# A change to a kernel

A Trainium2 kernel in raw Bass. Each change is traced through the code before it is run; then its result is given, and at the end why.

## The inputs

From the reference program:

~~~python
D_MODEL = 1024
BATCH = 1
SEQ = 256
DEPTH = 1
GRID_W = 64
CTX_LEN = 256
ATT_HEADS = 16
ATT_KV_HEADS = 4
ATT_HEAD_DIM = 64
ATT_GROUP = ATT_HEADS // ATT_KV_HEADS
WINDOW = 128
ATT_BLOCK = 128
ROPE_BASE = 10000.0
ATT_SCALE = ATT_HEAD_DIM ** -0.5
ML_HEADS = 4
ML_QK_DIM = 128
ML_V_DIM = 256
ML_CHUNK = 128
D_FF = 2816
CONV_W = 3
EPS = 1e-6
NEG_INF = -1e30
ATT_Q_W = ATT_HEADS * ATT_HEAD_DIM
ATT_KV_W = ATT_KV_HEADS * ATT_HEAD_DIM
ML_QK_W = ML_HEADS * ML_QK_DIM
ML_V_W = ML_HEADS * ML_V_DIM
ML_GATE_W = 2 * 2 * ML_HEADS
IN_SPLITS = (ATT_Q_W, ATT_KV_W, ATT_KV_W, ML_QK_W, ML_QK_W, ML_V_W, ML_V_W, ML_GATE_W, D_MODEL, D_MODEL)
IN_W = ATT_Q_W + 2 * ATT_KV_W + 2 * ML_QK_W + 2 * ML_V_W + ML_GATE_W + 2 * D_MODEL
DEPTH_2 = 2
HEAD_DIM = 64
H_FOX = 8
H_SB = 8
N_HEADS = H_FOX + H_SB
MIX_WIDTH = N_HEADS * HEAD_DIM
ATTN_IN = 3 * MIX_WIDTH + H_FOX
CONV_WIDTH = D_MODEL
CONV_K = 3
FFN_CONV_K = 3
Q_BLOCK = 128
N_ATTN = (DEPTH_2 + 1) // 2
def setup_inputs(seed=0):
    out = dict(first_inputs(seed))
    for name, value in second_inputs(seed + 1).items():
        if name != "x":
            out[name + "_2"] = value
    return out
def setup_inputs(seed=0):
    import zlib
    import numpy as np
    out = dict(_drawn_inputs(seed))
    spreads = {}
    factors = {'norm1_w': 8.0,
     'q_norm_w': 8.0,
     'k_norm_w': 8.0,
     'attn_sink': 8.0,
     'ml_norm_w': 25.28,
     'norm2_w': 7.335,
     'conv_b': 7.72,
     'attn_norm_2': 2.929,
     'fox_q_gain_2': 23.746,
     'fox_k_gain_2': 8.0,
     'sb_q_gain_2': 39.201,
     'sb_k_gain_2': 35.077,
     'conv_norm_2': 8.0,
     'ffn_norm_2': 8.0}
    for name, (base, spread) in spreads.items():
        noise = np.random.default_rng([zlib.crc32(name.encode()), seed]).standard_normal(out[name].shape)
        drawn = base * np.exp(spread * noise) if base else spread * noise
        out[name] = jnp.asarray(drawn.astype(out[name].dtype))
    for name, factor in factors.items():
        out[name] = (out[name] * factor).astype(out[name].dtype)
    return out
~~~

## The kernel

This version passes the check below. Parts that the changes do not touch are left out, as marked.

~~~python
import concourse.bass as bass
from concourse import mybir
from contextlib import ExitStack
import numpy as np
P = 128
D = 1024
KC = D // P
T = 256
HD = 64
FF = 2816
NF = FF // P
RING = 6
NEG = -1e30
EPS = 1e-6
W_IN_JOBS = (["mk"] * 4 + ["mq"] * 4 + ["mv"] * 4 + ["ak"] * 2 + ["mv"] * 4 + ["av"] * 2 + ["aq"] * 8 + ["mo"] * 8
             + ["ga"] * 8 + ["gm"] * 8)
S_BRANCH = len(W_IN_JOBS)
S_FFN1 = S_BRANCH + 3 * KC
S_ATT2 = S_FFN1 + 3 * NF
S_OUT2 = S_ATT2 + 24
S_FFN2 = S_OUT2 + KC
S_CONV = S_FFN2 + 3 * NF
S_FFN3 = S_CONV + 4 * KC
S_END = S_FFN3 + 3 * NF
MOD_FIRST = 2 * KC
# ... lines 26 to 46 left out
STREAM += [("w", s) for s in range(S_BRANCH, S_END)]
RAW_OF_W = {s: r for r, (kind, s) in enumerate(STREAM) if kind == "w"}
RAW_OF_MOD = {n: r for r, (kind, n) in enumerate(STREAM) if kind == "mod"}
# ... lines 50 to 56 stand in the diff
    late = n - held_of(first) + 1
    if i <= late:
        return first + (0 if i == 0 else (ups + 1) * i - 1) + j
    return first + (ups + 1) * late - 1 + ups + ups * (i - late - 1) + j
# ... lines 61 to 64 left out
FFN_LOOPS = (NF - held_of(S_FFN1) - 2) // 2
# ... lines 66 to 81 left out
PC = {}
# ... lines 83 to 86 left out
    PC[_name] = (_at, _at + _w)
    _at += _w
N_PARAMS = _at
# ... lines 90 to 92 left out
A_END = A_WORK + 3584
# ... lines 94 to 96 left out
def build(nc, xc_d, ccol_d, params_d, const_d, const1_d, const2_d, wgate_d, wf_d, stream_d, out_d):
# ... lines 98 to 100 left out
    with ctx:
# ... lines 102 to 106 left out
        whi = sb("whi", [P, RING, 1024], f32r)
        wlo = sb("wlo", [P, RING, 1024], f32r)
        X = sb("X", [P, KC, 2 * T])
        H = sb("H", [P, 4 * KC * T], f32r)
        Hh, Hl = (H[:, 2 * KC * T * i:2 * KC * T * (i + 1)].rearrange("p (k n) -> p k n", k=KC) for i in range(2))
        F = H[:, 0:2 * KC * T].rearrange("p (k h n) -> p k h n", k=KC, h=2)
        Fh, Fl = F[:, :, 0, :], F[:, :, 1, :]
# ... lines 114 to 116 left out
        AR = sb("arena", [P, A_END])
        K0 = sb("k0", [P, C_KEEP])
        KX = sb("kx", [P, C1_N])
        PR = sb("params", [P, N_PARAMS])
        MOD = sb("mod", [P, KC, 2, 2])
        MODB = sb("modb", [P, 4 * KC])
        SC = sb("sc", [P, 2 * KC])
        SM = sb("sm", [P, 352])
# ... lines 125 to 127 left out
        PS = ctx.enter_context(nc.psum_tensor("ps", [P, 8, 512], f32))
# ... lines 129 to 131 left out
        def pr(name, a=0, b=None, rows=slice(None)):
            lo, hi = PC[name]
            return PR[rows, lo + a:(hi if b is None else lo + b)]
        def ar(at, n, rows=slice(None)):
            return AR[rows, at:at + n]
# ... lines 137 to 150 left out
        n_v, n_y, n_t, n_r = (work[:, 512 * i:512 * i + 512] for i in range(4))
        h32 = work[:, 2048:3072].rearrange("p (s t) -> p s t", s=4)
# ... lines 153 to 167 left out
        sc2 = SM[:, 264:272]
        cwb = SM[:, 272:288].rearrange("p (s n) -> p s n", s=2)
# ... lines 170 to 174 left out
        b_scale = SM[:, 344:352]
# ... lines 176 to 189 left out
        blk_done = sem("blk_done")
        mod_used = sem("mod_used")
        mod_sum = sem("mod_sum")
        s_out = sem("out_written")
        def wait_raw(eng, r):
            eng.wait_ge(raw_in[r % RING], 16 * (r // RING + 1))
# ... lines 196 to 208 stand in the diff
            "tr_done", "av_done", "recip_bc", "t_ps", "gates2_ps", "fin_bc", "z_done", "r_done", "sbv_done", "fs_done",
            "ft_done", "fv_done", "sums_out")}
        block = ctx.enter_context(nc.Block())
        LOOPS = {f: FFN_LOOPS for f in FFN_STARTS}
        @block.sync
        def _(sp):
            def load(r, m=None):
# ... lines 216 to 225 left out
                src = stream_d[r] if m is None else stream_d[bass.ds(r + RING * m, 1)].rearrange("a p n -> p (a n)")
# ... lines 227 to 250 left out
        HU = [0, 16, 24, 32, 40, 48]
        @block.gpsimd
        def _(pool):
# ... lines 254 to 259 left out
            def rest(s, m=None):
                pool.wait_ge(hi_done, s + 1 if m is None else s + 1 + RING * m)
                slot, rslot = s % RING, RAW_OF_W[s] % RING
# ... lines 263 to 268 left out
            def x_unit(k):
                pool.tensor_tensor(sq[:, k, :], X[:, k, :], n_r, ALU.mult).then_inc(S["x_unit_pool"], 1)
# ... lines 271 to 308 left out
        for q, kind in enumerate(W_IN_JOBS):
# ... lines 310 to 315 left out
            else:
                bank = q if kind == "mk" else 0 if kind in ("mo", "gm") else len(_own) % 2
# ... lines 318 to 341 left out
            return u // 4, u % 2, (u // 2) % 2
        STEPS = 16
        SCORE_BANKS = [(1, 2), (3, 7)]
# ... lines 345 to 356 stand in the diff
        LAT_AT = [0, 256, 384, 512]
        def p_lat(h):
            return work[:, 768 * (h % 2):768 * (h % 2) + 768]
        def p_ctx(h):
            return work[:, 1536 + 1024 * (h % 2):2560 + 1024 * (h % 2)].rearrange("p (d n) -> p d n", d=2)
        a_P = [work[:, 512 * i:512 * i + 512] for i in range(3)] + [ar(A_QT, 512)]
        a_PT = [x.rearrange("p (h k q n) -> p h k q n", h=2, k=4, q=2) for x in (ar(A_MO, 2048), work[:, 1536:3584])]
        a_R = ar(A_QT + 512, T)
# ... lines 365 to 392 left out
        foxnm, foxsum, foxinv = SM[:, 292:308], SM[:, 308:324], SM[:, 324:340]
        FOX_Q = (slice(0, P), slice(P, P + T))
        def out_rows(n):
            if n >= 6:
                return [x[:, n - 5, :] for x in (Gh, Gl)]
            return [x[:, (n + 4) % KC, :] for x in (Gh, Gl)] if n < 4 else [x[:, n - 4, :] for x in (Fh, Fl)]
        tri = KX[:, C2_TRI:C2_TRI + 128]
        strict = KX[:, C2_MS:C2_MS + 384]
        spread2 = [Gl[0:40, k, :] for k in (0, 3)]
        head_rows = [Gh[0:40, 4, :], Gh[0:40, 5, :], Gl[0:40, 1, :], Gl[0:40, 2, :]]
        def fin_out(i):
# ... lines 404 to 414 stand in the diff
            def mm3(out, lh, ll, rh, rl, start, stop):
                pe.matmul(out, lh, rh, start=start, stop=False, skip_group_check=True)
                pe.matmul(out, lh, rl, start=False, stop=False, skip_group_check=True)
                return pe.matmul(out, ll, rh, start=False, stop=stop, skip_group_check=True)
            def w(s, k):
                return whi[:, s % RING, k * P:(k + 1) * P], wlo[:, s % RING, k * P:(k + 1) * P]
            def product_t(s, out, c0, n, norm=None, att=False):
                for k in range(KC):
                    if att:
# ... lines 424 to 430 stand in the diff
                    if norm is not None and norm >= LATE and k == KC - 3:
                        sumsq(norm, 0, KC - 2)
                if norm is not None and norm >= LATE:
                    sumsq(norm, KC - 2, KC)
            def product_halves(s, bank, norm=None):
                for k in range(KC):
                    if norm is not None:
                        pe.wait_ge(S["hl_done"], HU[norm] + k + 1)
                    wh_, wl_ = w(s, k)
                    pe.matmul(PS[:, bank, :], wh_, F[:, k, :, :].rearrange("p h n -> p (h n)"),
                              start=k == 0, stop=False, skip_group_check=True)
                    mm = pe.matmul(PS[:, bank, T:2 * T], wl_, Fh[:, k, :], start=False, stop=k == KC - 1,
                                   skip_group_check=True)
# ... lines 444 to 449 left out
            def product_n(s, width, k0, at, hi=Hh, lo=Hl):
                for c in range(D // width):
                    k = k0 + c
                    wide = min(width, 512)
                    for half in range(width // wide):
                        cols = slice(width * c + wide * half, width * c + wide * half + wide)
                        wh_, wl_ = whi[:, s % RING, cols], wlo[:, s % RING, cols]
                        for tt, (out, first) in at(half):
                            tok = slice(tt * P, tt * P + P)
                            pe.matmul(out, hi[:, k, tok], wh_, start=k == 0 and first, stop=False,
                                      skip_group_check=True)
                            pe.matmul(out, lo[:, k, tok], wh_, start=False, stop=False, skip_group_check=True)
                            mm = pe.matmul(out, hi[:, k, tok], wl_, start=False, stop=k == KC - 1,
                                           skip_group_check=True)
# ... lines 464 to 479 left out
            def sumsq(n, lo=0, hi=KC):
                for k in range(lo, hi):
                    pe.wait_ge(S["sq_ready"], 8 * n + k + 1)
                    mm = pe.matmul(ss_out(n), ones, sq[:, k, 0:T], start=k == 0, stop=k == KC - 1,
                                   skip_group_check=True)
                    if k == KC - 1:
                        mm.then_inc(S["ss_ready"], 1)
# ... lines 487 to 738 left out
            def att_recips(b):
                pe.wait_ge(S["recip"], b + 1)
                for qt in range(2):
                    for half in range(2):
                        u = 4 * b + 2 * qt + half
                        mm = pe.matmul(PS[HD * half:HD * half + HD, 6, T + P * qt:T + P * qt + P],
                                       rinv[:, u:u + 1].broadcast_to((P, HD)), ident, start=True, stop=True,
                                       skip_group_check=True)
# ... lines 747 to 788 left out
            def ffn(f, norm):
                nf = FFN_STARTS.index(f)
                base = DOWN[f]
                def step(i, m=None):
                    def v(n, per):
                        return n if m is None else n + per * m
                    for j in range(2):
                        s = up_block(f, 2, NF, i, j)
                        if (i, j) == (1, 1) and m is None:
                            pe.wait_ge(S["newton"], norm + 1)
                        pe.wait_ge(rest_done[0], v(REST_COUNT[s], 4))
                        if i >= 2 and j == (1 if f == S_FFN1 else 0):
                            pe.wait_ge(S["down_lo"], v(base + i - 1, 2))
                        elif i >= 2:
                            pe.wait_ge(S["conv"], v(4 * NF * nf + 4 * (i - 2) + 2 * j + 2, 8))
# ... lines 804 to 810 stand in the diff
                            pe.wait_ge(rest_done[1], v(REST_COUNT[s], 2))
                        else:
                            wait_rest(pe, s)
                        pe.wait_ge(S["down_lo"], v(base + i, 2))
# ... lines 815 to 817 left out
                with pe.Fori(0, LOOPS[f]) as m:
                    step(2, m)
                    step(3, m)
# ... lines 821 to 833 stand in the diff
                g, b = i // 4, i % 4
                pe.wait_ge(S["qk_sq"], 10 + i + 1)
                pe.wait_ge(S["evac_v"], v_before + 4)
# ... lines 837 to 887 left out
            def sb_later(h):
                pe.wait_ge(S["sb_sp"], 2 * h + 2)
                pe.wait_ge(S["sb_spm"], h + 1)
                bank = 2 + h % 2
                pe.matmul(PS[:, bank, 0:T], tri, sbS[h % 2][:, 0:T], start=True, stop=False, skip_group_check=True)
                pe.matmul(PS[:, bank, P:T], ones, sbS[h % 2][:, T:T + P], start=False, stop=True,
                          skip_group_check=True)
# ... lines 895 to 1036 left out
        def _(act):
# ... lines 1038 to 1054 left out
            act.wait_ge(S["c_clear"], 1)
            act.activation(c_cols[:, :, 0:2], c_raw.rearrange("p (k v) -> p k v", v=2), ACT.Silu)\
               .then_inc(S["silu_c"], 1)
            act.wait_ge(S["small"], 1)
            def squares(n):
                width = 2 * T if n == 0 else T
                for k in range(KC):
                    if n == 0:
                        if k % 2 == 0:
                            act.wait_ge(s_x[k // 2], 16)
                    else:
# ... lines 1066 to 1084 stand in the diff
            act.wait_ge(S["wg_clear"], 1)
            for d in range(2):
                for g in range(2):
                    at = 64 * g + 32 * d
                    act.activation(wg_raw.rearrange("p (k n) -> p k n", k=KC)[:, :, at:at + 4],
                                   wg_cols.rearrange("p (k n) -> p k n", k=KC)[:, :, 8 * d + 4 * g:8 * d + 4 * g + 4],
                                   ACT.Copy).then_inc(S["wg_put"], 1)
            act.wait_ge(S["wg_put"], 4)
            act.activation(wgh[:, :, :].rearrange("p k n -> p (k n)"), wg_raw, ACT.Copy).then_inc(S["wg_hi"], 1)
            rsqrt_start(0)
# ... lines 1095 to 1099 left out
            for k in range(KC):
                act.wait_ge(S["mod_ready"], k + 1)
                act.wait_ge(*((S["x_unit"], 1) if k == 0 else (S["x_unit_pool"], k)))
                for v in range(2):
                    u = 2 * k + v
                    act.activation(Hh[:, k, v * T:v * T + T], sq[:, k, v * T:v * T + T], ACT.Identity,
                                   bias=MOD[:, k, 0, v:v + 1], scale=SC[:, u:u + 1]).then_inc(S["hh_done"], 1)
# ... lines 1107 to 1110 left out
            def evac(q, split=True, upto=None):
                kind, bank = W_IN_JOBS[q], gp_bank[q]
# ... lines 1113 to 1171 left out
            for h in range(5):
                if h < 4:
# ... lines 1174 to 1178 left out
                    for d in range(2):
                        for c in range(2):
                            r = 32 * d + h
                            act.activation(p_ctx(h)[:, d, T * c:T * c + T], PS[:, 1, T * d:T * d + T], ACT.Exp,
                                           bias=uT[:, 2 + c, r:r + 1]).then_inc(S["ctx_exp"], 1)
# ... lines 1184 to 1230 left out
            for i in range(KC):
                act.wait_ge(S["att_out"], i + 1)
                act.activation(Hh[:, i, 0:T], attT[:, i, :], ACT.Copy).then_inc(S["t_hi"], 1)
            act.preload_act_table_set("sigmoid_and_others")
            act.activation(ar(A_V + 2048, 2048), ar(A_V + 2048, 2048), ACT.Sigmoid).then_inc(S["sig_done"], 1)
            for i in range(KC):
                act.wait_ge(S["mix_y"], 3 * i + 3)
                if 2 <= i < KC - 1:
                    act.wait_ge(blk_done, down_block(S_BRANCH, 2, KC, i - 2) + 1)
                act.activation(held_pair(S_BRANCH, KC, i)[0], PS[:, 4 + 2 * (i % 2), 0:T], ACT.Copy)\
                   .then_inc(S["down_hi"], 1)
                splits_upto(up_block(S_BRANCH, 2, KC, i, 1) + RING)
            splits_upto(S_FFN1 + 3)
# ... lines 1244 to 1261 stand in the diff
                splits_upto(f + 5)
                def step(i, m=None):
                    def v(n, per):
                        return n if m is None else n + per * m
                    def splits(s):
                        if m is None:
# ... lines 1268 to 1270 left out
                    slot = i % 2
                    for j in range(2):
                        tc = TC[slot][j]
                        act.wait_ge(blk_done, v(up_block(f, 2, NF, i, j) + 1, RING))
                        if i >= 2:
                            act.wait_ge(S["down_lo"], v(base + i - 1, 2))
# ... lines 1277 to 1290 stand in the diff
                    act.activation(gated, TC[slot][gate], ACT.Silu).then_inc(S["silu_done"], 1)
                    act.wait_ge(S["h_ff"], v(NF * nf + i + 1, 2))
                    if 2 <= i < NF - 2:
                        act.wait_ge(blk_done, v(down_block(f, 2, NF, i - 2) + 1, RING))
                    act.activation(held_pair(f, NF, i)[0], gated, ACT.Copy).then_inc(S["down_hi"], 1)
# ... lines 1296 to 1301 left out
                    step(3, m)
                nxt[0] += RING * LOOPS[f]
                for i in range(2 + 2 * LOOPS[f], NF):
# ... lines 1305 to 1311 stand in the diff
            act.preload_act_table_set("natural_log_exp_and_others")
            for k in range(KC):
                act.wait_ge(S["x_ready"], 8 + k + 1)
                act.activation(Vh[:, k, :], X[:, k, 0:T], ACT.Copy, scale=pr("anorm", k, k + 1)).then_inc(S["vh_done"], 1)
                act.activation(sq[:, k, 0:T], X[:, k, 0:T], ACT.Square).then_inc(S["sq_ready"], 1)
            splits_upto(S_ATT2 + RING)
            rsqrt_start(2)
            for u in range(KC):
                act.wait_ge(S["h32_done"], HU[2] + u + 1)
                act.activation(Fh[:, u, :], PS[:, 1 + u % 3, 0:T], ACT.Copy).then_inc(S["hh_done"], 1)
                if u % 2 == 1:
                    splits_upto(S_ATT2 + RING + u // 2)
            def row_rsqrt(g):
                act.wait_ge(S["st_done"], 10 + 4 * g + 4)
                y = PS[0:8, g % 2, T:2 * T]
                act.activation(y, PS[0:8, g % 2, 0:T], ACT.Ln, bias=epsc[0:8], scale=1.0 / HD)\
                   .then_inc(S["row_act"], 1)
                act.wait_ge(S["row_act"], 4 + 2 * g + 1)
                act.activation(y, y, ACT.Exp, scale=-0.5).then_inc(S["row_act"], 1)
            def heads_hi(g):
                act.wait_ge(S["rq_done"], 3 + g)
                act.activation(head_rows[g][0:8, :], PS[0:8, g % 2, T:2 * T], ACT.Copy).then_inc(S["heads_hi"], 1)
# ... lines 1334 to 1434 left out
        def _(dve):
            chain = [0]
            def link(ins):
                chain[0] += 1
                ins.then_inc(S["v_chain"], 1)
                dve.wait_ge(S["v_chain"], chain[0])
# ... lines 1441 to 1456 left out
            def newton(v, y, t, r, ss, scale, ready, wait_y):
                wait_y(1)
                link(dve.tensor_scalar(v, ss, scale, EPS, ALU.mult, ALU.add))
                wait_y(2)
                link(dve.scalar_tensor_tensor(t, v, -0.5, y, ALU.mult, ALU.mult))
                link(dve.tensor_tensor(t, t, y, ALU.mult))
                dve.scalar_tensor_tensor(r, t, 1.5, y, ALU.add, ALU.mult).then_inc(ready, 1)
            mods = [MOD_FIRST]
            def late_mods(upto):
                for n in range(mods[0], upto):
                    r, at = RAW_OF_MOD[n], n - MOD_FIRST
# ... lines 1468 to 1471 left out
            def first_norm():
                for k in range(0, KC, 2):
                    dve.wait_ge(S["sq_ready"], k + 2)
                    dve.tensor_tensor(sq[:, k, :], sq[:, k, :], sq[:, k + 1, :], ALU.add).then_inc(S["sq_sum"], 1)
# ... lines 1476 to 1487 left out
                dve.scalar_tensor_tensor(n_r, ss, 1.5, n_y, ALU.add, ALU.mult).then_inc(S["newton"], 1)
                dve.wait_ge(S["newton"], 1)
                dve.tensor_tensor(sq[:, 0, :], X[:, 0, :], n_r, ALU.mult).then_inc(S["x_unit"], 1)
                mod_finish(0)
                mod_copy(1)
                for k in range(KC):
# ... lines 1494 to 1504 left out
                    for v in range(2):
                        u = 2 * k + v
                        dve.wait_ge(S["hh_done"], u + 1)
                        dve.wait_ge(S["h32_done"], u + 1)
                        dve.tensor_tensor(Hl[:, k, v * T:v * T + T], PS[:, 5, T * v:T * v + T],
                                          Hh[:, k, v * T:v * T + T].bitcast(f32), ALU.subtract)\
                           .then_inc(S["hl_done"], 1)
                    if k + 1 < KC:
                        mod_finish(k + 1)
# ... lines 1514 to 1540 stand in the diff
            dve.wait_ge(S["gates_ps"], 1)
            dve.wait_ge(S["hl_done"], 16)
            dve.tensor_scalar(gt[0:GATE_P], PS[0:GATE_P, 4, :], pr("gateb", rows=slice(0, GATE_P)), None, ALU.add)\
               .then_inc(S["gate_add"], 1)
            link(dve.memset(on, 1.0))
            link(dve.memset(bb, 0.0))
            link(dve.memset(gg, 0.0))
            dve.wait_ge(S["gate_act"], 3)
            dve.wait_ge(S["gate_add"], 1)
            dve.wait_ge(S["evac_a"], N_MK)
# ... lines 1551 to 1566 left out
            dve.tensor_tensor(uu[0:36], gt[0:36], b0[0:36], ALU.subtract).then_inc(S["rows_ready"], 1)
# ... lines 1568 to 1571 left out
            dve.tensor_tensor(NG[0:36, 1, :], NG[0:36, 0, :], b0[0:36, 0:T], ALU.subtract).then_inc(S["em_arg"], 1)
            gains_of_queries()
            def evac(q):
                kind, bank = W_IN_JOBS[q], gp_bank[q]
# ... lines 1576 to 1639 left out
                    dve.scalar_tensor_tensor(r, t, 1.5, y, ALU.add, ALU.mult).then_inc(S["rq_done"], 1)
# ... lines 1641 to 1648 left out
                dve.tensor_tensor(dens, sums, dens, ALU.max).then_inc(S["comb_done"], 1)
# ... lines 1650 to 1728 left out
            for st in range(STEPS + 3):
# ... lines 1730 to 1737 left out
                if 1 <= st <= STEPS:
                    b, _, qt = unit(2 * st - 2)
# ... lines 1740 to 1765 left out
            for i in range(KC):
# ... lines 1767 to 1769 left out
                dve.tensor_tensor(y, pa, gaT[:, i, :], ALU.mult).then_inc(S["mix_y"], 1)
                dve.tensor_tensor(pm, pm, gmT[:, i, :], ALU.mult).then_inc(S["mix_y"], 1)
                dve.wait_ge(S["mix_y"], 3 * i + 2)
                dve.tensor_tensor(pm, pm, y, ALU.add).then_inc(S["mix_y"], 1)
                dve.wait_ge(S["down_hi"], i + 1)
                hi, lo = held_pair(S_BRANCH, KC, i)
                dve.tensor_tensor(lo, pm, hi.bitcast(f32), ALU.subtract).then_inc(S["down_lo"], 1)
            dve.scalar_tensor_tensor(sc2, MODB[:, 16:24], 1.0, pr("norm2"), ALU.add, ALU.mult)\
               .then_inc(S["small"], 1)
            def wait_sums(n, last, k):
                if k < KC - 2:
                    dve.wait_ge(S["sums_out"], 3 * (n - 1) + k // 2 + 1)
                else:
                    dve.wait_ge(blk_done, last + 1)
            def add_to_x(n, last, gate=None):
                for k in range(KC):
                    wait_sums(n, last, k)
                    acc = PS[:, k // 2, (k % 2) * T:(k % 2) * T + T]
                    done = S["fin"] if n == 6 else S["x_ready"]
                    if gate is None:
                        dve.tensor_tensor(X[:, k, 0:T], acc, X[:, k, 0:T], ALU.add).then_inc(done, 1)
# ... lines 1791 to 1820 stand in the diff
                gate = 1 if f == S_FFN1 else 0
                copies = NF * nf
                def rest(s, m=None):
                    dve.wait_ge(hi_done, s + 1 if m is None else s + 1 + RING * m)
                    dve.tensor_tensor(wlo[:, s % RING, :], raw[:, RAW_OF_W[s] % RING, :],
                                      whi[:, s % RING, :].bitcast(f32), ALU.subtract).then_inc(rest_done[1], 1)
                def step(i, m=None):
                    def v(n, per):
                        return n if m is None else n + per * m
                    slot = i % 2
                    if 1 <= i <= NF - held_of(f) and BY_VECTOR[down_block(f, 2, NF, i - 1)]:
# ... lines 1832 to 1853 stand in the diff
                            dve.wait_ge(S["cw_copy"], v(copies + i + 1, 2))
# ... lines 1855 to 1861 stand in the diff
                    h = PS[:, 4 + 2 * slot + gate, 0:T]
                    dve.tensor_tensor(h, h, TC[slot][1 - gate], ALU.mult).then_inc(S["h_ff"], 1)
                    dve.wait_ge(S["down_hi"], v(base + i + 1, 2))
                    hi, lo = held_pair(f, NF, i)
# ... lines 1866 to 1874 stand in the diff
                    step(2, m)
# ... lines 1876 to 1884 stand in the diff
                    wait_sums(2, S_ATT2 - 1, k)
                    dve.scalar_tensor_tensor(X[:, k, 0:T], PS[:, k // 2, (k % 2) * T:(k % 2) * T + T],
                                             MODB[:, 24 + k:25 + k], X[:, k, 0:T], ALU.mult, ALU.add)\
                       .then_inc(S["x_ready"], 1)
                if k >= 1:
                    dve.wait_ge(S["x_ready"], 8 + k)
                    dve.wait_ge(S["vh_done"], k)
                    dve.scalar_tensor_tensor(Vl[:, k - 1, :], X[:, k - 1, 0:T], pr("anorm", k - 1, k),
                                             Vh[:, k - 1, :].bitcast(f32), ALU.mult, ALU.subtract)\
                       .then_inc(S["vl_done"], 1)
# ... lines 1895 to 1928 left out
            def forget_part(n):
# ... lines 1930 to 1938 left out
                    dve.tensor_scalar(fr[4][0:8, :], fr[3][0:8, :], -1.0, None, ALU.mult).then_inc(S["cf_ready"], 1)
                else:
                    rows_r, src = ((cfk, fr[4]), (cfq, fr[3]))[n - 3]
# ... lines 1942 to 1950 left out
                dve.scalar_tensor_tensor(sp, z, 0.0, L, ALU.max, ALU.add).then_inc(S["sb_sp"], 1)
                if h >= 2:
                    dve.wait_ge(S["sb_arg"], h - 1)
                dve.scalar_tensor_tensor(lb, z, 0.0, L, ALU.min, ALU.subtract).then_inc(S["sb_sp"], 1)
# ... lines 1955 to 1957 left out
                dve.tensor_tensor(sp, sp, strict, ALU.mult).then_inc(S["sb_spm"], 1)
# ... lines 1959 to 1991 left out
            dve.tensor_copy(rcol, PS[:, 0, 0:2]).then_inc(S["rc_done"], 1)
# ... lines 1993 to 2016 left out
                    dve.tensor_copy(q2[:, j, :], PS[:, q_bank(j), 0:T]).then_inc(S["evac_v"], 1)
# ... lines 2018 to 2080 left out
                dve.tensor_tensor(lo, b_, hi.bitcast(f32), ALU.subtract).then_inc(S["down_lo"], 1)
# ... lines 2082 to 2096 left out
    at = {up_block(first, m, n, i, j) - first: u[i] for i in range(n) for j, u in enumerate(ups)}
# ... lines 2098 to 2104 left out
    at = np.cumsum([0, 1024, 256, 256, 512, 512, 1024, 1024, 16, 1024, 1024])
# ... lines 2106 to 2149 left out
        lo, hi = PC[name]
# ... lines 2151 to 2159 left out
    for name, src in (("qn", "q_norm_w"), ("kn", "k_norm_w"), ("foxq", "fox_q_gain_2"), ("foxk", "fox_k_gain_2"),
                      ("sbq", "sb_q_gain_2"), ("sbk", "sb_k_gain_2")):
# ... lines 2162 to 2175 left out
    put("cw0", taps(inp["conv_w"][0], 1, (0, 2), inp["conv_b"][0]))
# ... lines 2177 to 2225 left out
~~~

## The check

Each version is built for the chip and then run in the instruction-level simulator with its race detector on. The run must end, and the outputs must be finite and agree with the reference within bounds. A version can fail by a data race, a semaphore race, a deadlock, NaN or inf, wrong values, a read of memory that it has not written, or a refusal by the build. The simulator fills memory that was never written with NaN and refuses most reads of bytes that still belong to an earlier tile.

## Change 1, to the kernel above

~~~diff
--- before.py
+++ after.py
@@ -50,7 +50,7 @@
 def mods_upto(s):
     return MOD_FIRST + sum(MODS_BEHIND_CHUNK) + sum(MODS_BEHIND[:s + 1])
 FFN_STARTS = (S_FFN1, S_FFN2, S_FFN3)
-LATE_STARTS = {S_FFN2 + 2: 3, S_CONV + 2: 4, S_FFN3 + 2: 5}
+LATE_STARTS = {S_FFN1 + 2: 1, S_FFN2 + 2: 3, S_CONV + 2: 4, S_FFN3 + 2: 5}
 def held_of(first):
     return 3 if first == S_BRANCH else 4
 def up_block(first, ups, n, i, j):
@@ -196,13 +196,13 @@
         def wait_rest(eng, s):
             eng.wait_ge(rest_done[BY_VECTOR[s]], REST_COUNT[s])
         S = {n: sem(n) for n in (
-            "silu_c", "half_out", "vh_done", "vl_done", "rc_ps", "rc_done", "c_clear", "blank", "wg_clear", "wg_put", "sq_ready", "sq_sum", "y0_done", "hh_done", "wg_hi", "evac_a", "gate_act", "em_done", "qk_sq",
+            "silu_c", "half_out", "bias1", "shift_hi", "vh_done", "vl_done", "rc_ps", "rc_done", "c_clear", "blank", "wg_clear", "wg_put", "sq_ready", "sq_sum", "y0_done", "hh_done", "wg_hi", "evac_a", "gate_act", "em_done", "qk_sq",
             "row_act", "ctx_exp", "lat_exp", "ml_sq", "ml_act", "att_exp", "sink_act", "recip_out", "sig_done", "t_hi",
             "down_hi", "centre", "silu_done", "f_act", "sb_l", "sb_w", "fox_exp", "t2_hi", "cu_c", "mix_t",
-            "x_ready", "half_sum", "x_unit", "x_unit_pool", "b_scale", "newton", "h32_done", "hl_done", "small", "mod_ready", "evac_v", "gate_add", "gate_lf",
-            "rows_ready", "em_arg", "ut_ready", "row_v", "rq_done", "arg_done", "pmul_done", "comb_done",
+            "x_ready", "half_sum", "x_unit", "x_unit_pool", "b_scale", "newton", "h32_done", "hl_done", "small", "mod_ready", "evac_v", "gate_add",
+            "rows_ready", "em_arg", "ut_ready", "rq_done", "arg_done", "pmul_done", "comb_done",
             "ml_norm", "qk_fin", "mask_ready", "att_max", "pt_done", "sink_sum", "recip", "att_out", "ml_m32", "t_lo",
-            "mix_y", "down_lo", "scaled", "conv", "h_ff", "cw_copy", "f_add", "f_lf", "cf_ready", "sb_sp", "sb_spm",
+            "mix_y", "down_lo", "scaled", "conv", "h_ff", "cw_copy", "f_add", "cf_ready", "sb_sp", "sb_spm",
             "sb_arg", "sb_wm", "fox_max", "fox_pt", "fox_even", "t2_lo", "mix_cu", "fin", "wg_lo",
             "spread_ready", "decay_clear", "decay_hi", "decay_split", "heads_clear", "heads_ready", "heads_hi", "heads_split", "v_chain", "v_ones", "rot_fin", "rows_read", "c_across", "modb_done",
             "c_bc", "mod_t", "mod_copy", "ss_ready", "gates_ps", "u_t", "st_done", "bc_done", "qk_done", "pv_done", "rot_done", "rstd_bc", "sc_done",
@@ -345,12 +345,17 @@
         GM_AT = {0: 0, 3: 1, 5: 2, 7: 3, 9: 4, 11: 5, 15: 6, 16: 7}
         def held_pair(first, n, i):
             if first == S_BRANCH and i == n - 1:
-                return Hh[:, 0, T:2 * T], Hl[:, 0, T:2 * T]
+                return Hl[:, 2, T:2 * T], Hl[:, 3, T:2 * T]
             if first == S_BRANCH or i < n - 2:
                 return dh[:, i % 2, :], dl[:, i % 2, :]
             return Gh[:, KC - n + i, :], Gl[:, KC - n + i, :]
+        EXT = T + 2
+        Uh, Ul = (H[:, KC * EXT * i:KC * EXT * (i + 1)].rearrange("p (k n) -> p k n", k=KC) for i in range(2))
+        taps1 = ar(2048, 240).rearrange("p (i n) -> p i n", n=10)
+        cwb1 = SM[:, 32:52].rearrange("p (s n) -> p s n", s=2)
+        bias1 = SM[:, 52:56].rearrange("p (s n) -> p s n", s=2)
         def halved(f, i):
-            return f == S_FFN1 or i > 0
+            return f != S_FFN1 and i > 0
         DOWN = {S_BRANCH: 0, S_FFN1: KC, S_FFN2: KC + NF, S_CONV: KC + 2 * NF, S_FFN3: 2 * KC + 2 * NF}
         LAT = [(0, 0, 0, 256, KX[:, C1_MF:C1_MF + 256]), (0, 1, 128, 128, KX[:, C1_MF:C1_MF + 128]),
                (1, 0, 0, 128, KX[:, C1_MB + 128:C1_MB + 256]), (1, 1, 0, 256, KX[:, C1_MB:C1_MB + 256])]
@@ -404,11 +409,13 @@
             return PS[:, 4 + i % 2, T:2 * T] if i < 8 else PS[:, 0 if i < 12 else i % 2, 0:T]
         def fin_before(i):
             return i - 1 if i < 13 else i - 2
-        LATE = 3
+        LATE = 1
         def ss_out(n):
             if n == 0:
                 return PS[:, 1, :]
-            return PS[:, 4, 0:T] if n == 1 else PS[:, 0, 0:T] if n == 2 else PS[:, 7, T:2 * T]
+            return PS[:, 0, 0:T] if n == 2 else PS[:, 7, T:2 * T]
+        def taps_of(f):
+            return cwb1 if f == S_FFN1 else cwb
         FFP = {S_FFN1: ("cw0", 0), S_FFN2: ("cw1", 1), S_FFN3: ("cw2", 2)}
         @block.tensor
         def _(pe):
@@ -424,7 +431,7 @@
                         pe.wait_ge(S["t_lo"], KC + k + 1)
                     if norm is not None:
                         pe.wait_ge(S["hl_done"], HU[norm] + (2 * k + 2 if norm == 0 else k + 1))
-                    hi, lo = (Hh, Hl) if s < S_FFN1 else (Fh, Fl)
+                    hi, lo = (Hh, Hl) if s < S_FFN1 else (Uh, Ul) if s < S_ATT2 else (Fh, Fl)
                     mm = mm3(out, *w(s, k), hi[:, k, c0:c0 + n], lo[:, k, c0:c0 + n], k == 0, k == KC - 1)
                     if k == KC - 1:
                         mm.then_inc(blk_done, 1)
@@ -804,7 +811,8 @@
                         if halved(f, i):
                             product_halves(s, 4 + 2 * (i % 2) + j, norm if (i, j) == (0, 0) else None)
                         else:
-                            product_t(s, PS[:, 4 + 2 * (i % 2) + j, 0:T], 0, T, norm if j == 0 else None)
+                            n = EXT if f == S_FFN1 else T
+                            product_t(s, PS[:, 4 + 2 * (i % 2) + j, 0:n], 0, n, norm if (i, j) == (0, 0) else None)
                     if 1 <= i <= NF - held_of(f):
                         s = down_block(f, 2, NF, i - 1)
                         if BY_VECTOR[s]:
@@ -821,13 +829,6 @@
                 for i in range(2 + 2 * LOOPS[f], NF):
                     step(i)
                 last_downs(f, 2, NF)
-            def keep_running(s, n):
-                wait_rest(pe, s)
-                for _ in range(n):
-                    pe.matmul(PS[:, 7, T:2 * T], whi[:, s % RING, 0:P], whi[:, s % RING, 0:T], start=True, stop=True,
-                              skip_group_check=True)
-            sumsq(1)
-            keep_running(S_FFN1, 32)
             ffn(S_FFN1, 1)
             v_before = gp_after[-1]["v"]
             def head_sums(i):
@@ -1066,19 +1067,11 @@
                         act.wait_ge(S["x_ready"], 8 * (n - 1) + k + 1)
                     act.activation(sq[:, k, 0:width], X[:, k, 0:width], ACT.Square).then_inc(S["sq_ready"], 1)
             def rsqrt_start(n):
-                y = n_y if n == 0 else n_y[:, 0:T] if n == 1 else PS[:, 1, 0:T] if n == 2 else PS[:, 0, 0:T]
+                y = n_y if n == 0 else PS[:, 1, 0:T] if n == 2 else PS[:, 0, 0:T]
                 act.wait_ge(S["ss_ready"], n + 1)
                 act.activation(y, ss_out(n), ACT.Ln, bias=epsc, scale=1.0 / D).then_inc(S["y0_done"], 1)
                 act.wait_ge(S["y0_done"], 2 * n + 1)
                 act.activation(y, y, ACT.Exp, scale=-0.5).then_inc(S["y0_done"], 1)
-            def norm_hi(n, u, shift=None):
-                act.wait_ge(S["h32_done"], HU[n] + u + 1)
-                k, v = divmod(u, 2) if n == 0 else (u, 0)
-                out = Fh[:, k, :]
-                if shift is None:
-                    act.activation(out, h32[:, u % 4, :], ACT.Copy).then_inc(S["hh_done"], 1)
-                else:
-                    act.activation(out, h32[:, u % 4, :], ACT.Identity, bias=shift).then_inc(S["hh_done"], 1)
             act.preload_act_table_set("natural_log_exp_and_others")
             squares(0)
             act.wait_ge(s_wg, 16)
@@ -1244,18 +1237,13 @@
             def norm_late(n, scale):
                 for k in range(KC):
                     act.wait_ge(S["x_ready"], 8 * (n - 1) + k + 1)
-                    act.activation(Fh[:, k, :], X[:, k, 0:T], ACT.Copy, scale=scale(k)).then_inc(S["hh_done"], 1)
+                    out = Uh[:, k, 1:T + 1] if n == 1 else Fh[:, k, :]
+                    act.activation(out, X[:, k, 0:T], ACT.Copy, scale=scale(k)).then_inc(S["hh_done"], 1)
                     act.activation(sq[:, k, 0:T], X[:, k, 0:T], ACT.Square).then_inc(S["sq_ready"], 1)
                 if n != 4:
                     splits_upto(nxt[0])
                 act.preload_act_table_set("natural_log_exp_and_others")
                 rsqrt_start(n)
-            def norm(n, shift=None):
-                act.preload_act_table_set("natural_log_exp_and_others")
-                squares(n)
-                rsqrt_start(n)
-                for u in range(KC):
-                    norm_hi(n, u, None if shift is None else shift(u))
             def ffn(f):
                 nf, base = FFN_STARTS.index(f), DOWN[f]
                 act.preload_act_table_set("silu_and_others")
@@ -1277,14 +1265,14 @@
                         if halved(f, i):
                             act.activation(tc, PS[:, 4 + 2 * slot + j, T:2 * T], ACT.Copy).then_inc(S["half_out"], 1)
                         splits(up_block(f, 2, NF, i, j))
+                        act.wait_ge(S["scaled"], v(2 * NF * nf + 2 * i + j + 1, 4))
                         if f == S_FFN1:
-                            act.wait_ge(S["half_sum"], v(2 * i + j + 1, 4))
-                        else:
-                            act.wait_ge(S["scaled"], v(2 * NF * (nf - 1) + 2 * i + j + 1, 4))
+                            act.wait_ge(S["bias1"], v(2 * i + j + 1, 4))
                         act.wait_ge(S["cw_copy"], v(NF * nf + i + 1, 2))
-                        bias = cwb[:, slot, 6 + j:7 + j] if f == S_FFN1 else 0.0
-                        act.activation(tc, PS[:, 4 + 2 * slot + j, 0:T], ACT.Identity, bias=bias,
-                                       scale=cwb[:, slot, 3 * j:3 * j + 1]).then_inc(S["centre"], 1)
+                        bias = bias1[:, slot, j:j + 1] if f == S_FFN1 else 0.0
+                        at = 1 if f == S_FFN1 else 0
+                        act.activation(tc, PS[:, 4 + 2 * slot + j, at:at + T], ACT.Identity, bias=bias,
+                                       scale=taps_of(f)[:, slot, 3 * j:3 * j + 1]).then_inc(S["centre"], 1)
                     gate = 1 if f == S_FFN1 else 0
                     act.wait_ge(S["conv"], v(4 * NF * nf + 4 * i + 2 * gate + 2, 8))
                     gated = PS[:, 4 + 2 * slot + gate, 0:T]
@@ -1305,7 +1293,11 @@
                     step(i)
                 splits_upto(f + 3 * NF + 3)
             act.wait_ge(S["modb_done"], 1)
-            norm(1, lambda u: MODB[:, 8 + u:9 + u])
+            act.wait_ge(S["small"], 2)
+            act.wait_ge(S["x_ready"], 1)
+            act.activation(Uh[:, :, 0:EXT:EXT - 1], MODB[:, 8:16].unsqueeze(2).broadcast_to((P, KC, 2)), ACT.Copy,
+                           scale=-1.0).then_inc(S["shift_hi"], 1)
+            norm_late(1, lambda k: sc2[:, k:k + 1])
             ffn(S_FFN1)
             act.wait_ge(s_wf, 16)
             act.activation(wfh[:, :, :].rearrange("p k n -> p (k n)"), wf_raw, ACT.Copy).then_inc(S["wg_hi"], 1)
@@ -1514,27 +1506,6 @@
                     if k == 3:
                         dve.wait_ge(S["c_across"], 1)
                     late_mods(MOD_FIRST + MODS_AFTER_CHUNK[k])
-            def norm(n, scale, shift=None):
-                dve.wait_ge(S["ss_ready"], n + 1)
-                newton(n_v[:, 0:T], n_y[:, 0:T], n_t[:, 0:T], n_r[:, 0:T], ss_out(n),
-                       1.0 / D, S["newton"], lambda x: dve.wait_ge(S["y0_done"], 2 * n + x))
-                dve.wait_ge(S["newton"], n + 1)
-                for u in range(KC + 1):
-                    if u < KC:
-                        if u >= 4:
-                            dve.wait_ge(S["hl_done"], HU[n] + u - 3)
-                        dve.scalar_tensor_tensor(h32[:, u % 4, :], X[:, u, 0:T], scale(u), n_r[:, 0:T],
-                                                 ALU.mult, ALU.mult).then_inc(S["h32_done"], 1)
-                    if u >= 1:
-                        w_ = u - 1
-                        dve.wait_ge(S["hh_done"], HU[n] + w_ + 1)
-                        hi = Fh[:, w_, :].bitcast(f32)
-                        if shift is None:
-                            dve.tensor_tensor(Fl[:, w_, :], h32[:, w_ % 4, :], hi, ALU.subtract)\
-                               .then_inc(S["hl_done"], 1)
-                        else:
-                            dve.scalar_tensor_tensor(Fl[:, w_, :], h32[:, w_ % 4, :], shift(w_), hi,
-                                                     ALU.add, ALU.subtract).then_inc(S["hl_done"], 1)
             first_norm()
             dve.wait_ge(s_par2, 16)
             dve.wait_ge(s_k0b, 16)
@@ -1791,30 +1762,39 @@
                     else:
                         dve.scalar_tensor_tensor(X[:, k, 0:T], acc, gate(k), X[:, k, 0:T], ALU.mult, ALU.add)\
                            .then_inc(done, 1)
-            def add_and_norm_late(n, last, scale):
+            def add_and_norm_late(n, last, scale, gate=None):
                 if n != 4:
                     for i in range(2):
-                        copy_taps(S_FFN2 if n == 3 else S_FFN3, i)
+                        copy_taps({1: S_FFN1, 3: S_FFN2, 5: S_FFN3}[n], i)
                 for k in range(KC + 1):
                     if k < KC:
                         wait_sums(n, last, k)
                         acc = PS[:, k // 2, (k % 2) * T:(k % 2) * T + T]
-                        dve.tensor_tensor(X[:, k, 0:T], acc, X[:, k, 0:T], ALU.add).then_inc(S["x_ready"], 1)
+                        if gate is None:
+                            dve.tensor_tensor(X[:, k, 0:T], acc, X[:, k, 0:T], ALU.add).then_inc(S["x_ready"], 1)
+                        else:
+                            dve.scalar_tensor_tensor(X[:, k, 0:T], acc, gate(k), X[:, k, 0:T], ALU.mult, ALU.add)\
+                               .then_inc(S["x_ready"], 1)
+                    if n == 1 and k == 1:
+                        dve.wait_ge(S["shift_hi"], 1)
+                        link(dve.scalar_tensor_tensor(Ul[:, :, 0:EXT:EXT - 1],
+                                                      MODB[:, 8:16].unsqueeze(2).broadcast_to((P, KC, 2)), -1.0,
+                                                      Uh[:, :, 0:EXT:EXT - 1].bitcast(f32), ALU.mult, ALU.subtract))
                     if k >= 1:
                         w_ = k - 1
+                        hi, lo = [(u[:, w_, 1:T + 1] if n == 1 else f[:, w_, :]) for u, f in ((Uh, Fh), (Ul, Fl))]
                         dve.wait_ge(S["x_ready"], 8 * (n - 1) + w_ + 1)
                         dve.wait_ge(S["hh_done"], HU[n] + w_ + 1)
-                        dve.scalar_tensor_tensor(Fl[:, w_, :], X[:, w_, 0:T], scale(w_),
-                                                 Fh[:, w_, :].bitcast(f32), ALU.mult, ALU.subtract)\
-                           .then_inc(S["hl_done"], 1)
+                        dve.scalar_tensor_tensor(lo, X[:, w_, 0:T], scale(w_), hi.bitcast(f32),
+                                                 ALU.mult, ALU.subtract).then_inc(S["hl_done"], 1)
                 dve.wait_ge(S["ss_ready"], n + 1)
                 newton(n_t[:, T:2 * T], PS[:, 0, 0:T], n_t[:, 0:T], n_r[:, 0:T], ss_out(n),
                        1.0 / D, S["newton"], lambda x: dve.wait_ge(S["y0_done"], 2 * n + x))
                 dve.wait_ge(S["newton"], n + 1)
             def copy_taps(f, i, m=None):
-                lo = PC[FFP[f][0]][0] + 8 * i
-                src = PR[:, lo:lo + 8] if m is None else PR[:, bass.ds(lo + 16 * m, 8)]
-                dve.tensor_copy(cwb[:, i % 2, :], src).then_inc(S["cw_copy"], 1)
+                lo, n, table = (2048 + 10 * i, 10, AR) if f == S_FFN1 else (PC[FFP[f][0]][0] + 8 * i, 8, PR)
+                src = table[:, lo:lo + n] if m is None else table[:, bass.ds(lo + 2 * n * m, n)]
+                dve.tensor_copy(taps_of(f)[:, i % 2, :], src).then_inc(S["cw_copy"], 1)
             def ffn(f):
                 nf = FFN_STARTS.index(f)
                 base = DOWN[f]
@@ -1832,22 +1812,26 @@
                         rest(down_block(f, 2, NF, i - 1), m)
                     for j in range(2):
                         u, tc = PS[:, 4 + 2 * slot + j, :], TC[slot][j]
-                        both = m is None and i == 0 and f != S_FFN1
+                        both = m is None and i == 0
                         for jj in ((0, 1) if both and j == 0 else () if both else (j,)):
-                            uu_ = PS[:, 4 + 2 * slot + jj, 0:T]
+                            bank = PS[:, 4 + 2 * slot + jj, :]
+                            uu_ = bank[:, 1:T + 1] if f == S_FFN1 else bank[:, 0:T]
                             if halved(f, i):
-                                nth = v(2 * (NF - 1) * nf + 2 * i + jj + 1, 4)
+                                nth = v(2 * (NF - 1) * (nf - 1) + 2 * i + jj - 1, 4)
                                 dve.wait_ge(S["half_out"], nth)
                                 dve.tensor_tensor(uu_, uu_, TC[slot][jj], ALU.add).then_inc(S["half_sum"], 1)
-                                if f != S_FFN1:
-                                    dve.wait_ge(S["half_sum"], nth)
+                                dve.wait_ge(S["half_sum"], nth)
                             else:
-                                dve.wait_ge(blk_done, up_block(f, 2, NF, i, jj) + 1)
-                            if f != S_FFN1:
-                                dve.tensor_tensor(uu_, uu_, n_r[:, 0:T], ALU.mult).then_inc(S["scaled"], 1)
+                                dve.wait_ge(blk_done, v(up_block(f, 2, NF, i, jj) + 1, RING))
+                            if f == S_FFN1:
+                                dve.wait_ge(S["cw_copy"], v(copies + i + 1, 2))
+                                dve.tensor_scalar(bias1[:, slot, jj:jj + 1], bank[:, 0:1],
+                                                  cwb1[:, slot, 8 + jj:9 + jj], cwb1[:, slot, 6 + jj:7 + jj],
+                                                  ALU.mult, ALU.add).then_inc(S["bias1"], 1)
+                            dve.tensor_tensor(uu_, uu_, n_r[:, 0:T], ALU.mult).then_inc(S["scaled"], 1)
                         dve.wait_ge(S["centre"], v(2 * NF * nf + 2 * i + j + 1, 4))
                         if f == S_FFN1:
-                            parts = ((1, T, 0), (0, T - 1, 1))
+                            parts = ((0, T, 0), (0, T, 2))
                         else:
                             parts = ((1, T, 0), (2, T, 0))
                         for n, (lo, hi, src) in enumerate(parts):
@@ -1855,7 +1839,7 @@
                             if n == 1:
                                 dve.wait_ge(S["conv"], v(4 * NF * nf + 4 * i + 2 * j + 1, 8))
                             dve.scalar_tensor_tensor(tc[:, lo:hi], u[:, src:src + hi - lo],
-                                                     cwb[:, slot, 3 * j + 1 + n:3 * j + 2 + n], tc[:, lo:hi],
+                                                     taps_of(f)[:, slot, 3 * j + 1 + n:3 * j + 2 + n], tc[:, lo:hi],
                                                      ALU.mult, ALU.add).then_inc(S["conv"], 1)
                     dve.wait_ge(S["conv"], v(4 * NF * nf + 4 * i + 4, 8))
                     dve.wait_ge(S["silu_done"], v(NF * nf + i + 1, 2))
@@ -1866,9 +1850,6 @@
                     dve.tensor_tensor(lo, h, hi.bitcast(f32), ALU.subtract).then_inc(S["down_lo"], 1)
                     if m is not None or i + 2 < NF:
                         copy_taps(f, i + 2, m)
-                if f == S_FFN1:
-                    copy_taps(f, 0)
-                    copy_taps(f, 1)
                 step(0)
                 step(1)
                 with dve.Fori(0, LOOPS[f]) as m:
@@ -1876,9 +1857,15 @@
                     step(3, m)
                 for i in range(2 + 2 * LOOPS[f], NF):
                     step(i)
-            add_to_x(1, S_FFN1 - 1, lambda k: MODB[:, k:k + 1])
+            taps_in = pr("cw0").rearrange("p (i n) -> p i n", n=8)
+            link(dve.tensor_copy(taps1[:, :, 0:8], taps_in))
+            for j in range(2):
+                link(dve.scalar_tensor_tensor(taps1[:, :, 8 + j:9 + j], taps_in[:, :, 3 * j:3 * j + 1], -1.0,
+                                              taps_in[:, :, 3 * j + 1:3 * j + 2], ALU.mult, ALU.subtract))
+                link(dve.tensor_tensor(taps1[:, :, 8 + j:9 + j], taps1[:, :, 8 + j:9 + j],
+                                       taps_in[:, :, 3 * j + 2:3 * j + 3], ALU.subtract))
             dve.wait_ge(S["small"], 2)
-            norm(1, lambda u: sc2[:, u:u + 1], lambda u: MODB[:, 8 + u:9 + u])
+            add_and_norm_late(1, S_FFN1 - 1, lambda k: sc2[:, k:k + 1], lambda k: MODB[:, k:k + 1])
             ffn(S_FFN1)
             for k in range(KC + 1):
                 if k < KC:
~~~

### Trace

1. Hunks in order.
- `LATE_STARTS` gains `S_FFN1 + 2: 1`.
- The semaphore list gains `bias1`, `shift_hi` and loses `gate_lf`, `row_v`, `f_lf`.
- `held_pair` for branch i = 7 moves to `Hl[:, 2, T:2T]` and `Hl[:, 3, T:2T]`. `EXT` = 258, `Uh`/`Ul` over H, `taps1` in the arena at 2048..2287, `cwb1` and `bias1` in SM 32..55 are new. `halved` excludes FFN1.
- `LATE` goes 3 to 1, `ss_out(1)` moves to bank 7 T:2T, and `taps_of` is added.
- `product_t` reads `Uh, Ul` for FFN1 with N = 258 in banks 4..7; `keep_running` and `sumsq(1)` go.
- Scalar engine: `rsqrt_start(1)` writes bank 0. `norm_hi` and `norm` go. `norm_late` serves n = 1. The centre waits on `scaled` and `bias1`. A shift write signals `shift_hi`.
- Vector engine: `norm` goes, `add_and_norm_late(1, ...)` replaces it, `copy_taps` reads `taps1`, and the step gets `bias1`, `scaled` and new `half_out` counts. `taps1` is built before the norm.

2. Is the algebra right? Let s be W·shift. Column 0 and column 257 hold -shift, so the product there is -s, while columns 1..256 hold W·(scale·x), later multiplied by `n_r`. Adding s everywhere makes the two edge columns zero, which is the zero padding of the convolution. The constant is b + s(c0+c1+c2). `taps1[8+j]` is -c0-c1, then minus c2, and `bias1` is (-s)·(-(c0+c1+c2)) + b. The parts `(0, T, 0)` and `(0, T, 2)` give the left and right neighbours around a centre at column 1. The values agree.

3. Sizes of U. Each is 8·258 = 2064 elements, so `Uh` is H 0..2063 and `Ul` is H 2064..4127. H has 8192. `0:EXT:EXT-1` yields 0 and 257, two columns, matching the broadcast `(P, KC, 2)`. The output of 258 fp32 fits a bank of 512.

4. Does the held pair collide with U? `Hl[:, 2, T:2T]` begins at 4096+1024+256 = 5376, past 4127. It is written after `mix_y` 24, thus after the i = 7 up products that read Hl. The last branch downs may read it while `Uh` is being written, and the ranges are disjoint. Closed by the new address.

5. Bank 7. `sumsq(1)` writes columns 256..511, and the product of (1,1) writes 0..257 of the same bank. `if (i, j) == (1, 1) and m is None: pe.wait_ge(S["newton"], norm + 1)` holds that product until the vector engine's last newton step. Newton reads `ss_out`, and the scalar engine's read precedes it through `y0_done`. Closed. The y in bank 0 is written after `ss_ready` 2, which needs `sq_ready` 16, hence all of `x_ready` 1..8, so the accumulators there have been read. The first FFN1 down waits for `down_lo` of i = 0, which follows newton. Closed.

6. Shift columns. The scalar engine waits `modb_done`, `small` 2 and `x_ready` 1. The vector engine increments `x_ready` at k = 0 and waits `shift_hi` only at k = 1, so there is no cycle. `link` waits for the `Ul` edge write before the first `hl_done` of this norm, and `product_t` waits `hl_done` 17 before reading k = 0. Both halves are ordered.

7. FFN1 step counts. For i = 0, `both` is true: two `bias1` and two `scaled` at j = 0, and the scalar engine waits 1 and then 2. For i = 2, m = 0, jj = 0: `scaled` is the 5th, and the wait is 0+4+0+1 = 5. At m = 7, i = 3 (trip 17), j = 1: 6+2+28 = 36 and the producer's count is 2·17+2 = 36. Last, i = 21, j = 1: 44. For FFN2, nf = 1, i = 0: wait 45, after 44. `half_out` for nf = 1, i = 1, jj = 0: 0+2+0-1 = 1. For nf = 2, i = 1: 42+2-1 = 43, after the 42 of FFN2. These close.

8. Taps buffers. `copy_taps(f, i + 2)` overwrites slot i%2 after the `conv` and `silu_done` waits of step i, and the centres precede those. `bias1[:, slot, jj]` is rewritten two steps later by the vector engine, which had waited for the earlier `centre`. The 240 columns demand 24 groups of 10, so `cw0` must be 192 wide to match; its width and the arena and SM maps are left out. No verdict rests on them.

9. A removed block takes its increments with it. The old vector-side `norm(1)` made three per-unit signals:
- `hl_done`, 8: still made by `.then_inc(S["hl_done"], 1)` in the late form.
- `newton`, 1: still made.
- `h32_done`, 8: made by `dve.scalar_tensor_tensor(h32[:, u % 4, :], ...).then_inc(S["h32_done"], 1)`.

The scalar side made `hh_done` 8, `sq_ready` 8 and `y0_done` 2, and `norm_late(1)` makes all of those. `add_and_norm_late` and `norm_late` contain no `h32_done` increment. Does a later wait count on these 8?

10. It does. Before ATT2 the scalar engine runs `for u in range(KC): act.wait_ge(S["h32_done"], HU[2] + u + 1)`, with `HU = [0, 16, 24, 32, 40, 48]` unchanged. Norm 0 accounts for 16: the vector engine waits `u + 1` for u = 0..15. The old norm 1 raised it to 24. Norm 2 then supplied its 8 units, waited as 25..32 and read one each from `PS[:, 1 + u % 3, 0:T]`. After the change norm 2 starts from 16, so its 8 signals end at 24.

11. Could the left-out producer of norm 2 supply more? It is unchanged, and in the passing version the waits 25..32 had to gate one unit each; a surplus would release the scalar engine before its bank was filled. With 8 signals the total is 24 and the wait for 25 never clears at u = 0. If the producer also waits for `hh_done` to reuse its three banks, it stops even sooner, at 19.

12. Nothing frees it. `Fh` and `hh_done` 25 are never produced, and the scalar queue is held in program order before all later work, so the final outputs cannot come. FFN3 and the later norms use the late form and do not add `h32_done`, and they come after in any case.

13. Other place: `LATE = 1` makes norm 2 also satisfy `norm >= LATE`. If a left-out ATT2 call passes `norm=2` to `product_t`, `sumsq(2)` would be issued inside it as well. That call is not printed. The point would only matter from the same phase on, and nothing is charged to it.

14. Weighing. FFN1 itself traces clean in values, banks and counts on the printed lines. The certain fault on every schedule is the missing 8 increments of `h32_done`: the scalar engine waits for 25 while at most 24 arrive. The forecast is a hang at the start of the second attention block. The remaining doubt is the unprinted width of `cw0` and the arena map.

Verdict before the run: it deadlocks (chance of passing: 3 in 100).

### Result

The version deadlocked.

~~~text
DeadlockException: Deadlock detected!
simulate(): machine quiescent with 33 timeline(s) still parked — deadlock:
  core 0 I-1026: parked on SemWait { wait: SyncWait { sync_type: semaphore, id: 119, ant_name: Some("hi_done"), wait_mode: sem_ge_imm, wait_value: Some(150), wait_reg: None }, receive_overhead_ns: 35 }
  core 0 I-11361: parked on SemWait { wait: SyncWait { sync_type: semaphore, id: 141, ant_name: Some("hh_done"), wait_mode: sem_ge_imm, wait_value: Some(25), wait_reg: None }, receive_overhead_ns: 7 }
[cut]
~~~

## Trying a fix

Steps 9 to 12 found it: without norm 1's eight `h32_done` signals, `hh_done` 25 and splits through `hi_done` 150 never come; the message is cut. Replacing the signals also suits left-out waits. Step 13's `LATE = 1` likely duplicates `sumsq(2)`; only norm 1 should join late norms.

~~~diff
--- before.py
+++ after.py
@@ -410,5 +410,5 @@
         def fin_before(i):
             return i - 1 if i < 13 else i - 2
-        LATE = 1
+        LATE = 3
         def ss_out(n):
             if n == 0:
@@ -436,7 +436,7 @@
                     if k == KC - 1:
                         mm.then_inc(blk_done, 1)
-                    if norm is not None and norm >= LATE and k == KC - 3:
+                    if norm is not None and (norm == 1 or norm >= LATE) and k == KC - 3:
                         sumsq(norm, 0, KC - 2)
-                if norm is not None and norm >= LATE:
+                if norm is not None and (norm == 1 or norm >= LATE):
                     sumsq(norm, KC - 2, KC)
             def product_halves(s, bank, norm=None):
@@ -1792,4 +1792,8 @@
                        1.0 / D, S["newton"], lambda x: dve.wait_ge(S["y0_done"], 2 * n + x))
                 dve.wait_ge(S["newton"], n + 1)
+                if n == 1:
+                    for k in range(KC):
+                        dve.memset(n_t[:, k:k + 1], 0.0).then_inc(S["h32_done"], 1)
+                    dve.wait_ge(S["h32_done"], HU[2])
             def copy_taps(f, i, m=None):
                 lo, n, table = (2048 + 10 * i, 10, AR) if f == S_FFN1 else (PC[FFP[f][0]][0] + 8 * i, 8, PR)
~~~

Eight memsets raise `h32_done` from 16 to 24, so norm 2 supplies 25 to 32 as before. They write `n_t` after newton has finished with it, and the wait for 24 orders them before FFN1. FFN1 still calls `sumsq(1)` through `product_t`, while norm 2 keeps its former path. The left-out arena and SM maps, and counts after the hang that no run has reached, remain the risk. Chance of passing: 77 in 100.

The patched version passed the check.

The pass bears out that raising `h32_done` to 24 before norm 2 cures the deadlock, although `LATE = 3` came back in the same patch; it was not run on a chip. The eight memsets carry no data that is used, and the wait for `HU[2]` adds a little order. Rebasing the printed scalar wait in norm 2 is the other place, if no left-out wait shares that base. "likely duplicates `sumsq(2)`" guessed at left-out lines; no run tested the memsets without the `LATE` hunks, so the need for those hunks is unproven.

## Why change 1 failed

The rule comes from the code's arithmetic: a wait on a cumulative semaphore holds only while every earlier phase supplies the signals in its base. Before the change, the vector `norm(1, ...)` supplied them through `h32`, which the late form no longer uses. A chip run (not run) would hang too: the Trainium skill's page on debugging hangs lists unsatisfiable semaphore waits as a cause.

The trace in hindsight. The forecast was right, and steps 9 and 10 decided it.

One slip, step 9: "made three per-unit signals". Only `hl_done` and `h32_done` are per unit, 8 each; `newton` is incremented once.

Steps 10 and 11 rested on the left-out producer of norm 2, and step 11's stop "at 19" was conditional; no printed line gives the final `h32_done`. The pass of the patched version settles, for the simulator, the doubts about the `cw0` width and the arena and SM maps (step 8), which stand unchanged in it. It does not settle `LATE = 1` with norm 2 (step 13), because the patched version sets `LATE = 3`. No run shown found a fault there, and step 13 was right to charge nothing to it.

To carry over. When one phase is moved to a helper that no longer increments a cumulative semaphore, list every later wait on that semaphore and recount its base, even where a shared table such as `HU` still holds for sibling semaphores.
